# A change to a kernel

A Trainium2 kernel in Tile for eight cores. Each change is traced through the code before it is run; then its result is given, and at the end why.

## The inputs

From the reference program:

~~~python
D_MODEL = 1024
BATCH = 1
SEQ = 1024
DEPTH = 1
D_CONV = D_MODEL // 2
CONV_WIDTH = 31
M_INNER = D_MODEL // 2
M_HEADS = 4
M_HEAD_DIM = M_INNER // M_HEADS
QK_CONV_WIDTH = 4
CHUNK = 64
N_GROUPS = 4
E_PER_GROUP = 8
N_EXPERTS = N_GROUPS * E_PER_GROUP
TOP_K = 2
D_EXPERT = D_MODEL // 2
EXPERT_ROWS = 128
RMS_EPS = 1e-6
LN_EPS = 1e-5
IN_WIDTHS = (D_CONV, D_CONV, M_INNER, M_INNER, M_INNER, M_INNER, M_HEADS, M_HEADS, D_MODEL, D_MODEL)
D_IN = 2 * D_CONV + 4 * M_INNER + 2 * M_HEADS + 2 * D_MODEL
kernel_name = "hybrid_conformer_mlstm_hmoe_adaln"
_drawn_inputs = setup_float32
def setup_float32(seed: int = 0) -> dict:
    key = jax.random.key(0)
    ks = jax.random.split(key, 32)
    L, D = DEPTH, D_MODEL
    def nrm(k, shape, scale):
        return jax.random.normal(k, shape, jnp.float32) * scale
    b_if = jnp.concatenate([
        nrm(ks[6], (L, M_HEADS), 0.1),
        jnp.linspace(3.0, 6.0, M_HEADS, dtype=jnp.float32)[None, :] + nrm(ks[7], (L, M_HEADS), 0.1)], axis=-1)
    return {
        "x": nrm(ks[0], (BATCH, SEQ, D), 1.0),
        "c": nrm(ks[1], (BATCH, D), 1.0),
        "w_ada": nrm(ks[2], (L, D, 6 * D), 0.5 * D ** -0.5),
        "b_ada": nrm(ks[3], (L, 6 * D), 0.02),
        "g_norm1": 1.0 + nrm(ks[4], (L, D), 0.02),
        "w_in": nrm(ks[5], (L, D, D_IN), D ** -0.5),
        "b_if": b_if,
        "conv_dw_w": nrm(ks[8], (L, CONV_WIDTH, D_CONV), CONV_WIDTH ** -0.5),
        "conv_dw_b": nrm(ks[9], (L, D_CONV), 0.02),
        "conv_ln_g": 1.0 + nrm(ks[10], (L, D_CONV), 0.02),
        "conv_ln_b": nrm(ks[11], (L, D_CONV), 0.02),
        "w_conv_out": nrm(ks[12], (L, D_CONV, D), D_CONV ** -0.5),
        "qk_conv_w": nrm(ks[13], (L, QK_CONV_WIDTH, 2 * M_INNER), QK_CONV_WIDTH ** -0.5),
        "qk_conv_b": nrm(ks[14], (L, 2 * M_INNER), 0.02),
        "m_norm_g": 1.0 + nrm(ks[15], (L, M_INNER), 0.02),
        "w_m_out": nrm(ks[16], (L, M_INNER, D), M_INNER ** -0.5),
        "w_out": nrm(ks[17], (L, D, D), D ** -0.5),
        "g_norm2": 1.0 + nrm(ks[18], (L, D), 0.02),
        "w_rg": nrm(ks[19], (L, D, N_GROUPS), D ** -0.5),
        "b_rg": nrm(ks[20], (L, N_GROUPS), 0.01),
        "w_re": nrm(ks[21], (L, D, N_EXPERTS), D ** -0.5),
        "b_re": nrm(ks[22], (L, N_EXPERTS), 0.01),
        "w_e_gate": nrm(ks[23], (L, N_EXPERTS, D, D_EXPERT), D ** -0.5),
        "w_e_up": nrm(ks[24], (L, N_EXPERTS, D, D_EXPERT), D ** -0.5),
        "w_e_down": nrm(ks[25], (L, N_EXPERTS, D_EXPERT, D), D_EXPERT ** -0.5),
        "g_final": 1.0 + nrm(ks[26], (D,), 0.02),
    }
def setup_float32(seed=0):
    import zlib
    import numpy as np
    out = dict(_drawn_inputs(seed))
    spreads = {}
    factors = {'b_ada': 2.913,
     'g_norm1': 8.0,
     'conv_dw_b': 8.0,
     'conv_ln_g': 8.0,
     'conv_ln_b': 8.0,
     'qk_conv_b': 8.0,
     'm_norm_g': 8.0,
     'g_norm2': 5.55,
     'b_rg': 8.0,
     'b_re': 8.0,
     'g_final': 2.8}
    for name, (base, spread) in spreads.items():
        noise = np.random.default_rng([zlib.crc32(name.encode()), seed]).standard_normal(out[name].shape)
        drawn = base * np.exp(spread * noise) if base else spread * noise
        out[name] = __import__('jax').numpy.asarray(drawn.astype(out[name].dtype))
    for name, factor in factors.items():
        out[name] = (out[name] * factor).astype(out[name].dtype)
    return out
def setup_inputs():
    return {k: jnp.asarray(v).astype(jnp.bfloat16) for k, v in setup_float32(0).items()}
~~~

## The kernel

This version passes the check below. Parts that the changes do not touch are left out, as marked.

~~~python
import numpy as np
import concourse.bass as bass
from concourse import mybir
RG = [list(range(8))]
NEG = -1.0e30
NP = 2
def input_shard_spec():
    A = ("core_a", "core_b", "hbm")
    return {
        "w_ada": (None, None, A),
        "w_e_gate": (None, A, None, None),
        "w_e_up": (None, A, None, None),
        "w_e_down": (None, A, None, None),
    }
def _const_table():
    t = np.zeros((128, 384), np.float32)
    p = np.arange(128)
    t[:, 0:128] = np.eye(128)
    t[:, 128:256] = (p[:, None] <= p[None, :])
    t[:, 256:384] = (p[:, None] < p[None, :])
    return t
def _core_table():
# ... lines 23 to 38 left out
def kernel(tc, ins, outs):
    nc = tc.nc
    bf, f32, f16, fr = (mybir.dt.bfloat16, mybir.dt.float32, mybir.dt.float16, mybir.dt.float32r)
    i32, u32 = mybir.dt.int32, mybir.dt.uint32
    AF, OP, AX = mybir.ActivationFunctionType, mybir.AluOpType, mybir.AxisListType
    V, S, G, T = nc.vector, nc.scalar, nc.gpsimd, nc.tensor
    ds = bass.ds
    ctab = nc.inline_tensor(_const_table(), name="ctab")
    ptab = nc.inline_tensor(_core_table(), name="ptab")
    pid = nc.sync.partition_id()
    head = (pid >> 1).with_bounds(min_val=0, max_val=3)
    x, w_in = ins["x"], ins["w_in"]
    def bcast(ap, n):
        return ap.unsqueeze(len(ap.shape)).to_broadcast(list(ap.shape) + [n])
    def exch(o, i, pat, kind, **kw):
        with tc.collective(replica_groups=RG, shared_outs=[o], sems=1) as cc:
            (r,) = cc.sems
            inc = cc.remote_dma_broadcast_einops(o, i, remote_sem=r, **{kind: pat}, **kw)
            cc.wait_inc(r, inc, acquire=[o])
    with (
        tc.sbuf_pool(name="keep", bufs=1) as K,
        tc.psum_pool(name="ps", bufs=8) as PS,
        tc.tile_pool(name="dr", bufs=1, space=bass.MemoryType.DRAM) as DR,
    ):
        def ps(shape, dt, name):
            return PS.tile(shape, dt, name=name, tag="b")
        A = tc.sbuf_pool(name="pa", bufs=1)
        PA = A.__enter__()
        X_ = tc.sbuf_pool(name="px", bufs=1)
        PX = X_.__enter__()
        rows = PA.tile([128, 128], bf, name="rows")
        V.memset(rows[:], 0.0)
        def ld(dst, src, eng=None):
            return (eng or nc.sync).dma_start(out=dst, in_=src)
        r128 = lambda ap: ap.rearrange("(k p) -> k p", p=128)
        ld(rows[0:8, :], r128(ins["c"][0]))
        ct = K.tile([128, 384], f32, name="ct")
        ld(ct[:], ctab[:, :])
        wada = PX.tile([128, 8, 768], bf, name="wada")
# ... lines 78 to 90 left out
        pt = K.tile([128, 784], f32, name="pt")
        ld(pt[:], ptab[:, :, :][ds(pid, 1)].rearrange("o p f -> (o p) f"))
        dww = PA.tile([128, 64], bf, name="dww")
# ... lines 94 to 96 left out
        bif8 = PA.tile([128, 8], bf, name="bif8")
        ld(bif8[:], ins["b_if"][0:1, :].to_broadcast([128, 8]), nc.scalar)
        brt = PA.tile([128, 36], bf, name="brt")
        ld(brt[:, 0:4], ins["b_rg"][0:1, :].to_broadcast([128, 4]), nc.scalar)
        ld(brt[:, 4:36], ins["b_re"][0:1, :].to_broadcast([128, 32]), nc.scalar)
        xt = PX.tile([128, 8, 1024], bf, name="xt")
        for j in range(8):
            ld(xt[:, j, :], x[0][128 * j:128 * j + 128, :], nc.scalar if j % 2 else nc.sync)
        wr = PX.tile([128, 8, 840], bf, name="wr")
# ... lines 106 to 111 left out
        xo = K.tile([128, 1024], bf, name="xo")
        ld(xo[:], x[0][ds(pid * 128, 128), :])
        wrt_b = PA.tile([128, 8, 36], bf, name="wrt_b")
        ld(wrt_b[:, :, 0:4], ins["w_rg"][0].rearrange("(k p) c -> p k c", p=128))
        ld(wrt_b[:, :, 4:36], ins["w_re"][0].rearrange("(k p) c -> p k c", p=128))
        idf, tri, stri = ct[:, 0:128], ct[:, 128:256], ct[:, 256:384]
        idb = K.tile([128, 128], bf, name="idb")
        V.tensor_copy(idb[:], idf)
        ones_f = K.tile([128, 128], f32, name="ones_f")
        V.memset(ones_f[:], 1.0)
        nhf = K.tile([128, 8], f32, name="nhf")
        V.memset(nhf[:], -0.5)
        def rsq(out, ms, n=1):
            G.tensor_tensor(out, ms, nhf[:, 0:n], op=OP.pow)
        ones_r = K.tile([128, 128], fr, name="ones_r")
# ... lines 127 to 129 left out
        cols = K.tile([128, 128], f32, name="cols")
        V.tensor_copy(cols[:], pr[:])
        sc = PA.tile([128, 8], f32, name="sc")
        th = PA.tile([128, 8], f32, name="th")
# ... lines 134 to 136 left out
        cs = PA.tile([128, 8, 2], f16, name="cs")
        V.tensor_copy(cs[:, :, 0], sc[:])
        V.tensor_tensor(cs[:, :, 1], sc[:], cs[:, :, 0], op=OP.subtract)
        pm = ps([128, 6, 2], f32, "pm")
# ... lines 141 to 143 left out
        msend = K.tile([128, 6], f32, name="msend")
        mt = PA.tile([128, 6, 2], f32, name="mt")
        V.tensor_copy(mt[:], pm[:])
        V.tensor_tensor(msend[:], mt[:, :, 0], mt[:, :, 1], op=OP.add)
        mall = K.tile([128, 8, 6], f32, name="mall")
        exch(mall[:], msend[:], "R p f -> S p R f", "repeat")
        mod = K.tile([128, 48], f32, name="mod")
        V.tensor_tensor(mod[:], mall[:].rearrange("p r f -> p (r f)"), cols[:, 16:64], op=OP.add)
        bc = K.tile([128, 5, 8], f32, name="bc")
        a1 = K.tile([128, 8], f32, name="a1")
        V.scalar_tensor_tensor(a1[:], mod[:, 8:16], 1.0, cols[:, 8:16], op0=OP.add, op1=OP.mult)
        sh16 = K.tile([128, 8], f16, name="sh16")
# ... lines 156 to 161 left out
        ss = PA.tile([128, 8], f32, name="ss")
        junk = PX.tile([128, 1024], bf, name="junk")
        xT = PX.tile([128, 8, 1024], fr, name="xT")
# ... lines 165 to 170 left out
        ms = PA.tile([128, 8], f32, name="ms")
        V.tensor_scalar(ms[:], ss[:], 1.0 / 1024, 1e-6, op0=OP.mult, op1=OP.add)
        rstd = K.tile([128, 8], f32, name="rstd")
        rsq(rstd[:], ms[:], 8)
        std = PA.tile([128, 8], f32, name="std")
        V.tensor_tensor(std[:], ms[:], rstd[:], op=OP.mult)
        V.tensor_scalar(std[:], std[:], 1.0 / 128, None, op0=OP.mult)
        rbc = K.tile([128, 1024], f32, name="rbc")
        stdr = PX.tile([128, 1024], fr, name="stdr")
        for h in range(2):
            p1 = ps([128, 512], f32, "p1")
            p2 = ps([128, 512], f32, "p2")
            for j4 in range(4):
                j = 4 * h + j4
                dg = PA.tile([128, 128], f32, name="dg", bufs=2)
                V.tensor_scalar(dg[:], idf, rstd[:, j:j + 1], None, op0=OP.mult)
                T.matmul(p1[:, 128 * j4:128 * j4 + 128], ones_f[:], dg[:], start=True, stop=True)
                dr = PA.tile([128, 128], fr, name="dr", bufs=2)
# ... lines 189 to 192 left out
        wc = PX.tile([128, 8, 512], fr, name="wc")
        wt = PX.tile([128, 8, 452], fr, name="wt")
# ... lines 195 to 201 left out
        ifm = PA.tile([128, 8, 2, 4], f32, name="ifm")
        V.tensor_tensor(ifm[:], wr[:, :, 832:840].rearrange("p k (a b) -> p k a b", a=2),
                        pt[:, 4:12].rearrange("p (a b) -> p a b", a=2).unsqueeze(1).to_broadcast([128, 8, 2, 4]), op=OP.mult)
        ifs = PA.tile([128, 8, 2], f32, name="ifs")
        V.tensor_reduce(ifs[:], ifm[:], axis=AX.X, op=OP.add)
        ifb = PA.tile([128, 8, 2], bf, name="ifb")
# ... lines 208 to 211 left out
        shc = PX.tile([128, 512], fr, name="shc")
        sht = PX.tile([128, 452], fr, name="sht")
# ... lines 214 to 232 left out
        for g in range(2):
            raw = PA.tile([128, 1032], f16, name=f"raw{g}")
# ... lines 235 to 242 left out
        vt = K.tile([128, 8, 130], fr, name="vt")
        cst = K.tile([128, 2], f32, name="cst")
# ... lines 245 to 247 left out
        gsend = PA.tile([128, 8, 320], f16, name="gsend")
        ift = PA.tile([128, 8, 4], f32, name="ift")
        rhalf = PA.tile([128, 8], f32, name="rhalf")
# ... lines 251 to 259 left out
        grcv = K.tile([128, 8, 320], f16, name="grcv")
        exch(grcv[:], gsend[:], "R p S f -> S p R f", "rearrange")
        U = PA.tile([128, 1064], f16, name="U")
        V.memset(U[:, 0:33], 0.0)
        for h in range(2):
# ... lines 265 to 271 left out
            tb = PA.tile([128, 512], f32, name="tb", bufs=2)
            ta = PA.tile([128, 512], f32, name="ta", bufs=2)
# ... lines 274 to 279 left out
        Y_ = tc.sbuf_pool(name="py", bufs=1)
        PY = Y_.__enter__()
        pw = ps([128, 32], f32, "pw")
        dw2 = PY.tile([32, 128], bf, name="dw2")
        V.tensor_copy(dw2[:].rearrange("p (d c) -> p d c", d=2), dww[0:32, :].unsqueeze(1).to_broadcast([32, 2, 64]))
        T.matmul(pw[:], dw2[:], idb[0:32, 0:32], start=True, stop=True)
        wl = PY.tile([128, 32], f32, name="wl")
        V.tensor_scalar(wl[:], pw[:], 0.5, None, op0=OP.mult)
        wp = PY.tile([128, 16], f32, name="wp")
# ... lines 289 to 293 left out
        D = PY.tile([128, 16, 64], f16, name="D")
        G.tensor_tensor(D[0:64], idf[0:64, 0:64].unsqueeze(1).to_broadcast([64, 16, 64]), bcast(wp[0:64, :], 64), op=OP.mult)
        G.tensor_tensor(D[64:128], idf[64:128, 64:128].unsqueeze(1).to_broadcast([64, 16, 64]), bcast(wp[64:128, :], 64), op=OP.mult)
        onesb = PY.tile([128, 128], bf, name="onesb")
        V.memset(onesb[:], 1.0)
        bdw = PY.tile([128, 64], bf, name="bdw")
        V.memset(bdw[:], 0.0)
        ld(bdw[0:1, :], ins["conv_dw_b"][0].rearrange("(o c) -> o c", o=1)[:, ds(pid * 64, 64)])
        csend = PY.tile([128, 8, 64], f32, name="csend")
# ... lines 303 to 309 left out
        crcv = K.tile([128, 8, 64], f32, name="crcv")
        exch(crcv[:], csend[:], "R p S f -> S p R f", "rearrange")
        qT = K.tile([128, 512], f16, name="qT")
        kT = K.tile([128, 1024], f16, name="kT")
        for g in range(2):
            dq = PY.tile([128, 4, 128], f16, name="dq", bufs=2)
            G.tensor_tensor(dq[:], idf.unsqueeze(1).to_broadcast([128, 4, 128]), bcast(cols[:, 78 + 4 * g:82 + 4 * g], 128), op=OP.mult)
            for h in range(2):
# ... lines 318 to 322 left out
                else:
                    qs = PY.tile([128, 2, 2, 128], f32, name="qs", bufs=2)
                    S.activation(qs[:].rearrange("p a b c -> p (a b c)"), pq[:], AF.Silu, bias=cols[:, 76:77])
                    q0 = PY.tile([128, 2, 128], f32, name="q0", bufs=2)
# ... lines 327 to 329 left out
        bsel = PY.tile([128, 2, 4], f32, name="bsel")
        V.tensor_tensor(bsel[:], bif8[:].rearrange("p (a b) -> p a b", a=2), pt[:, 4:12].rearrange("p (a b) -> p a b", a=2), op=OP.mult)
        bia = PY.tile([128, 2], f32, name="bia")
        V.tensor_reduce(bia[:], bsel[:], axis=AX.X, op=OP.add)
        ig = PY.tile([128, 2, 8], f32, name="ig")
        V.tensor_tensor(ig[:].rearrange("p a j -> p j a"), ift[:, :, 0:2], ift[:, :, 2:4], op=OP.add)
        V.tensor_tensor(ig[:], ig[:], bcast(bia[:], 8), op=OP.add)
        ab = PY.tile([128, 8], f32, name="ab")
# ... lines 338 to 340 left out
        lf = PY.tile([128, 8], f32, name="lf")
# ... lines 342 to 345 left out
        Fs = PY.tile([8, 256], f32, name="Fs")
# ... lines 347 to 349 left out
        off = PY.tile([8, 1], f32, name="off")
        V.tensor_copy(off[:], po[:])
        F = PY.tile([8, 128], f32, name="F")
        V.tensor_scalar(F[:], Fs[:, 0:128], off[:], None, op0=OP.add)
        gr = PY.tile([8, 128], f32, name="gr")
        V.tensor_tensor(gr[:], Fs[:, 128:256], F[:], op=OP.subtract)
        cm = PY.tile([8, 128], f32, name="cm")
# ... lines 357 to 359 left out
        tm = PY.tile([8, 8], f32, name="tm")
        V.tensor_tensor(tm[:], ptm[:], tri[0:8, 0:8], op=OP.mult)
        tms = PY.tile([8, 8], f32, name="tms")
        sl = PY.tile([8, 8], f32, name="sl")
        V.tensor_scalar(sl[:], tri[0:8, 0:8], -1.0, 1.0, op0=OP.mult, op1=OP.add)
        V.tensor_tensor(tms[:], ptm[:], sl[:], op=OP.mult)
        pmx = PY.tile([8, 1], f32, name="pmx")
        V.tensor_reduce(pmx[:], tms[:], axis=AX.X, op=OP.max)
        nM = PY.tile([8, 128], f32, name="nM")
        V.tensor_scalar(nM[:], cm[:], pmx[:], -1.0, op0=OP.max, op1=OP.mult)
        nmt = PY.tile([8, 128], f32, name="nmt")
# ... lines 371 to 374 left out
        nmb = PY.tile([128, 512], f32, name="nmb")
# ... lines 376 to 379 left out
        gc = PY.tile([128, 12], f32, name="gc")
        V.tensor_copy(gc[:], pgc[:, 0:12])
        flo = PY.tile([128, 4], f32, name="flo")
        S.activation(flo[:], gc[:, 8:12], AF.Exp)
        dgA = PY.tile([128, 2, 512], f32, name="dgA")
# ... lines 385 to 387 left out
        P = PY.tile([128, 8, 512], fr, name="P")
        for s in range(8):
            i0 = s // 2
            n = 512 - 128 * i0
            pS = ps([128, 512], f32, "pS")
            T.matmul(pS[:, 0:n], kT[:, 128 * s:128 * s + 128], qT[:, 128 * i0:512], start=True, stop=True)
            E = PY.tile([128, 512], f32, name="E", bufs=3)
# ... lines 395 to 397 left out
            V.tensor_tensor(P[:, s, 0:n], pS[:, 0:n], E[:, 0:n], op=OP.mult)
        hs_ = PY.tile([128, 8, 128], f32, name="hs_")
        pav = [ps([128, 2, 130], f32, "pav") for _ in range(2)]
        for i in range(4):
            for s in range(2 * i + 2):
                o = 128 * (i - s // 2)
                T.matmul(pav[i // 2][:, i % 2, :], P[:, s, o:o + 128], vt[:, s, :], start=s == 0, stop=s == 2 * i + 1)
        den = PY.tile([128, 4], f32, name="den")
# ... lines 406 to 410 left out
        dpar = PY.tile([128, 2, 4], f32, name="dpar")
# ... lines 412 to 416 left out
        hrcv = K.tile([128, 8, 128], f32, name="hrcv")
        exch(hrcv[:], hs_[:], "R p S f -> S p R f", "rearrange")
        wrt = K.tile([128, 8, 36], f32, name="wrt")
        G.tensor_copy(wrt[:], wrt_b[:])
        brf = K.tile([128, 36], f32, name="brf")
# ... lines 422 to 424 left out
        B_ = tc.sbuf_pool(name="pb", bufs=1)
        PB = B_.__enter__()
        wfr = {}
        for nm, kt in (("w_conv_out", 4), ("w_m_out", 4), ("w_out", 8)):
            t = PB.tile([128, kt, 1024], fr, name="fr_" + nm)
            wfr[nm] = t
            src = ins[nm][0].rearrange("(k p) c -> p k c", p=128)
            for k in range(0, kt, 2):
                st = PB.tile([128, 2, 1024], bf, name="stg", bufs=2)
                ld(st[:], src[:, k:k + 2, :])
                G.tensor_copy(t[:, k:k + 2, :], st[:])
        rowt = PB.tile([128, 5, 1024], f32, name="rowt")
        for m in range(5):
            for h in range(2):
                pb = ps([128, 512], f32, "pb")
# ... lines 440 to 442 left out
                (S.copy if h else V.tensor_copy)(rowt[:, m, 512 * h:512 * h + 512], pb[:])
        def layer_stats(src, n, out, name):
            st = PB.tile([128, 6], f32, name="bn" + name, bufs=2)
            V.bn_stats(st[:], src)
            V.bn_aggr(out, st[:])
        mv = PB.tile([128, 2], f32, name="mv")
        layer_stats(crcv[:].rearrange("p r c -> p (r c)"), 512, mv[:], "c")
        rs = PB.tile([128, 1], f32, name="rs")
        V.tensor_scalar(rs[:], mv[:, 1:2], 1e-5, None, op0=OP.add)
        rsq(rs[:], rs[:])
        un = PB.tile([128, 512], f32, name="un")
        V.tensor_scalar(un[:], crcv[:].rearrange("p r c -> p (r c)"), mv[:, 0:1], rs[:], op0=OP.subtract, op1=OP.mult)
        pu = ps([128, 4, 128], f32, "pu")
        uT = PB.tile([128, 4, 128], fr, name="uT")
# ... lines 457 to 460 left out
        hm = PB.tile([128, 4, 128], f32, name="hm")
        hv = hrcv[:].rearrange("p (h a) c -> p h a c", a=2)
        V.tensor_tensor(hm[:], hv[:, :, 0, :], hv[:, :, 1, :], op=OP.add)
        mh = PB.tile([128, 4, 2], f32, name="mh")
        for h in range(4):
            layer_stats(hm[:, h, :], 128, mh[:, h, :], "h")
        rh = PB.tile([128, 4], f32, name="rh")
# ... lines 468 to 471 left out
        ho = PB.tile([128, 512], f32, name="ho")
# ... lines 473 to 475 left out
        hT = PB.tile([128, 4, 128], fr, name="hT")
        for k in range(4):
            T.transpose(ph[:, k, :], ho[:, 128 * k:128 * k + 128], idf)
        mg5 = PB.tile([128, 4], f32, name="mg5")
        V.tensor_scalar(mg5[:], cols[:, 72:76], 0.5, None, op0=OP.mult)
        V.tensor_tensor(hT[:], ph[:], bcast(mg5[:], 128), op=OP.mult)
        mg = PB.tile([128, 1024], f32, name="mg")
        for h in range(2):
# ... lines 484 to 487 left out
            t1 = PB.tile([128, 512], f32, name="t1", bufs=2)
# ... lines 489 to 493 left out
            t2 = PB.tile([128, 512], f32, name="t2", bufs=2)
# ... lines 495 to 497 left out
        mT = PB.tile([128, 8, 128], fr, name="mT")
# ... lines 499 to 503 left out
        x1 = K.tile([128, 1024], f32, name="x1")
        for h in range(2):
            hs = slice(512 * h, 512 * h + 512)
            py = ps([128, 512], f32, "py")
# ... lines 508 to 511 left out
        s2 = PB.tile([128, 1], f32, name="s2")
        jk = PB.tile([128, 1024], bf, name="jk")
# ... lines 514 to 516 left out
        h2 = PB.tile([128, 1024], f32, name="h2")
        V.scalar_tensor_tensor(h2[:], x1[:], s2[:], rowt[:, 1, :], op0=OP.mult, op1=OP.mult)
        V.tensor_tensor(h2[:], h2[:], rowt[:, 2, :], op=OP.add)
        h2b = PB.tile([128, 1024], bf, name="h2b")
        V.tensor_copy(h2b[:], h2[:])
        h2all = DR.tile([1024, 1024], bf, name="h2all")
        exch(h2all[:], h2b[:], "R p f -> S (R p) f", "repeat")
        h2T = PB.tile([128, 8, 128], f32, name="h2T")
# ... lines 525 to 532 left out
        lg = PB.tile([128, 36], f32, name="lg")
        V.tensor_tensor(lg[:], pl[:], brf[:], op=OP.add)
        gm = PB.tile([128, 1], f32, name="gm")
        V.tensor_reduce(gm[:], lg[:, 0:4], axis=AX.X, op=OP.max)
        oh = PB.tile([128, 4], f32, name="oh")
        V.tensor_scalar(oh[:], lg[:, 0:4], gm[:], None, op0=OP.is_equal)
        tg = PB.tile([128, 4], f32, name="tg")
        V.tensor_scalar(tg[:], lg[:, 0:4], gm[:], None, op0=OP.subtract)
        S.activation(tg[:], tg[:], AF.Tanh, scale=0.5)
        tq = PB.tile([128, 4], f32, name="tq")
# ... lines 543 to 545 left out
        pg = PB.tile([128, 1], f32, name="pg")
        V.tensor_reduce(pg[:], tg[:], axis=AX.X, op=OP.add)
        V.reciprocal(pg[:], pg[:])
        pen = PB.tile([128, 4], f32, name="pen")
        V.tensor_scalar(pen[:], oh[:], -1.0, -NEG, op0=OP.add, op1=OP.mult)
        lm = PB.tile([128, 4, 8], f32, name="lm")
# ... lines 552 to 554 left out
        m8 = PB.tile([128, 8], f32, name="m8")
        V.max(m8[:], lmf)
        dd = PB.tile([128, 2], f32, name="dd")
# ... lines 558 to 562 left out
        e1 = PB.tile([128, 32], f32, name="e1")
        e2 = PB.tile([128, 32], f32, name="e2")
        V.tensor_scalar(e1[:], lmf, m8[:, 0:1], dd[:, 0:1], op0=OP.is_equal, op1=OP.mult)
        V.tensor_scalar(e2[:], lmf, m8[:, 1:2], dd[:, 1:2], op0=OP.is_equal, op1=OP.mult)
        rsend = PB.tile([128, 8, 4], f32, name="rsend")
        V.tensor_tensor(rsend[:].rearrange("p s e -> p (s e)"), e1[:], e2[:], op=OP.add)
        rw = K.tile([128, 8, 4], f32, name="rw")
        exch(rw[:], rsend[:], "R p S f -> S p R f", "rearrange")
        gtb = K.tile([128, 2, 1024], f32, name="gtb")
        G.tensor_copy(gtb[:], rowt[:, 3:5, :])
        B_.__exit__(None, None, None)
        C_ = tc.sbuf_pool(name="pc", bufs=1)
        PC = C_.__enter__()
        iot = PC.tile([128, 1024], f32, name="iot")
        G.iota(iot[:], pattern=[[1, 1024]], base=0, channel_multiplier=0, allow_small_or_imprecise_dtypes=True)
        tokv = PC.tile([128, 8, 2], f32, name="tokv")
        G.iota(tokv[:, :, 0], pattern=[[1, 8]], base=0, channel_multiplier=0, allow_small_or_imprecise_dtypes=True)
        G.iota(tokv[:, :, 1], pattern=[[0, 8]], base=0, channel_multiplier=1, allow_small_or_imprecise_dtypes=True)
        ind = PC.tile([128, 8, 4], f32, name="ind")
        V.tensor_scalar(ind[:], rw[:], 0.0, None, op0=OP.is_gt)
        ce = PC.tile([128, 8, 4], f32, name="ce")
        V.memset(ce[:, 0, :], 0.0)
        for j in range(1, 8):
            V.tensor_tensor(ce[:, j, :], ce[:, j - 1, :], ind[:, j - 1, :], op=OP.add)
        prk = ps([128, 32], f32, "prk")
        T.matmul(prk[:], stri, ind[:].rearrange("p j e -> p (j e)"), start=True, stop=False)
        T.matmul(prk[:], ones_f[:], ce[:].rearrange("p j e -> p (j e)"), start=False, stop=True)
        rk = PC.tile([128, 32], f32, name="rk")
        V.scalar_tensor_tensor(rk[:], prk[:], 1.0, ind[:].rearrange("p j e -> p (j e)"), op0=OP.add, op1=OP.mult)
        V.tensor_scalar(rk[:], rk[:], -1.0, None, op0=OP.add)
        tw = PC.tile([128, 8, 4, 4], bf, name="tw")
        V.tensor_copy(tw[:, :, :, 0:2], tokv[:].unsqueeze(2).to_broadcast([128, 8, 4, 2]))
        V.tensor_copy(tw[:, :, :, 2], rw[:])
        V.tensor_tensor(tw[:, :, :, 3], rw[:], tw[:, :, :, 2], op=OP.subtract)
        NE = 4 * NP
        wts = []
        for e in range(4):
            wg = PC.tile([128, 8, 512], bf, name="wg", bufs=2)
            ld(wg[:], ins["w_e_gate"][0, e].rearrange("(k p) f -> p k f", p=128))
            wu = PC.tile([128, 8, 512], bf, name="wu", bufs=2)
            ld(wu[:], ins["w_e_up"][0, e].rearrange("(k p) f -> p k f", p=128))
            wd = PC.tile([128, 4, 1024], bf, name="wd", bufs=2)
            ld(wd[:], ins["w_e_down"][0, e].rearrange("(k p) f -> p k f", p=128))
            wts.append((wg, wu, wd))
        ys = PC.tile([128, NE, 1024], bf, name="ys")
        sct = PC.tile([128, NE, 1024], bf, name="sct")
        for e in range(4):
            wg, wu, wd = wts[e]
            for b in range(NP):
                q = e * NP + b
                oh_ = PC.tile([128, 8, 128], bf, name="oh_", bufs=2)
                for j in range(8):
                    V.tensor_scalar(oh_[:, j, :], iot[:, 128 * b:128 * b + 128], rk[:, 4 * j + e:4 * j + e + 1], None, op0=OP.is_equal)
                pid_ = ps([128, 4], f32, "pid_")
                for j in range(8):
                    T.matmul(pid_[:], oh_[:, j, :], tw[:, j, e, :], start=j == 0, stop=j == 7)
                sl4 = PC.tile([128, 4], f32, name="sl4", bufs=2)
                V.tensor_copy(sl4[:], pid_[:])
                idx = PC.tile([128, 2], f32, name="idx", bufs=2)
                V.scalar_tensor_tensor(idx[:, 0:1], sl4[:, 0:1], 128.0, sl4[:, 1:2], op0=OP.mult, op1=OP.add)
                V.tensor_tensor(idx[:, 1:2], sl4[:, 2:3], sl4[:, 3:4], op=OP.add)
                iu = PC.tile([128, 1], u32, name="iu", bufs=2)
                V.tensor_copy(iu[:], idx[:, 0:1])
                V.tensor_scalar(sct[:, q, :], iot[:], idx[:, 0:1], None, op0=OP.is_equal)
                xg = PC.tile([128, 1024], bf, name="xg", bufs=2)
                G.indirect_dma_start(out=xg[:], out_offset=None, in_=h2all[:], in_offset=bass.IndirectOffsetOnAxis(ap=iu[:, 0:1], axis=0))
                pxg = ps([128, 8, 128], bf, "pxg")
                for k in range(8):
                    T.transpose(pxg[:, k, :], xg[:, 128 * k:128 * k + 128], idb[:])
                xgT = PC.tile([128, 8, 128], bf, name="xgT", bufs=2)
                V.tensor_copy(xgT[:], pxg[:])
                pg_ = ps([128, 4, 128], f32, "pg_")
                pu_ = ps([128, 4, 128], f32, "pu_")
                for (w, p_) in ((wg, pg_), (wu, pu_)):
                    for f in range(4):
                        for k in range(8):
                            T.matmul(p_[:, f, :], w[:, k, 128 * f:128 * f + 128], xgT[:, k, :], start=k == 0, stop=k == 7)
                sg = PC.tile([128, 4, 128], f32, name="sg", bufs=2)
                S.activation(sg[:], pg_[:], AF.Silu)
                hb = PC.tile([128, 4, 128], bf, name="hb", bufs=2)
                V.tensor_tensor(hb[:], sg[:], pu_[:], op=OP.mult)
                for h in range(2):
                    pd = ps([128, 512], f32, "pd")
                    for f in range(4):
                        T.matmul(pd[:], hb[:, f, :], wd[:, f, 512 * h:512 * h + 512], start=f == 0, stop=f == 3)
                    S.activation(ys[:, q, 512 * h:512 * h + 512], pd[:], AF.Copy, scale=idx[:, 1:2])
        ysend = PC.tile([128, 8, 1024], bf, name="ysend")
        for j in range(8):
            for h in range(2):
                pcm = ps([128, 512], f32, "pcm")
                for q in range(NE):
                    T.matmul(pcm[:], sct[:, q, 128 * j:128 * j + 128], ys[:, q, 512 * h:512 * h + 512], start=q == 0, stop=q == NE - 1)
                (S.copy if h else V.tensor_copy)(ysend[:, j, 512 * h:512 * h + 512], pcm[:])
        yr = PC.tile([128, 8, 1024], bf, name="yr")
        exch(yr[:], ysend[:], "R p S f -> S p R f", "rearrange")
        x2 = PC.tile([128, 1024], f32, name="x2")
# ... lines 659 to 665 left out
        s3 = PC.tile([128, 1], f32, name="s3")
        jk2 = PC.tile([128, 1024], bf, name="jk2")
# ... lines 668 to 670 left out
        ob = PC.tile([128, 1024], bf, name="ob")
        V.scalar_tensor_tensor(ob[:], x2[:], s3[:], gtb[:, 1, :], op0=OP.mult, op1=OP.mult)
        oall = PC.tile([128, 8, 1024], bf, name="oall")
        exch(oall[:], ob[:], "R p f -> S p R f", "repeat")
        ld(outs[0][0].rearrange("(r p) d -> p r d", p=128), oall[:])
        C_.__exit__(None, None, None)
~~~

## The check

Each version is built for the chip and then run in the instruction-level simulator with its race detector on. The run must end, and the outputs must be finite and agree with the reference within bounds. A version can fail by a data race, a semaphore race, a deadlock, NaN or inf, wrong values, a read of memory that it has not written, or a refusal by the build. The simulator fills memory that was never written with NaN and refuses most reads of bytes that still belong to an earlier tile. Tile gives a tile its slot at its first write; tiles of one tag take their slots in the order in which the code first writes them, while other ready work may be reordered; a deadlock over slots is found when the kernel is built.

## Change 1, to the kernel above

~~~diff
--- before.py
+++ after.py
@@ -3,14 +3,11 @@
 from concourse import mybir
 RG = [list(range(8))]
 NEG = -1.0e30
-NP = 2
+CAP = 256
 def input_shard_spec():
     A = ("core_a", "core_b", "hbm")
     return {
         "w_ada": (None, None, A),
-        "w_e_gate": (None, A, None, None),
-        "w_e_up": (None, A, None, None),
-        "w_e_down": (None, A, None, None),
     }
 def _const_table():
     t = np.zeros((128, 384), np.float32)
@@ -277,8 +274,34 @@
             V.scalar_tensor_tensor(U[0:64, 32 + 512 * h:544 + 512 * h], tb[0:64, :], 1.0, ta[0:64, :], op0=OP.add, op1=OP.mult)
             V.scalar_tensor_tensor(U[64:128, 33 + 512 * h:545 + 512 * h], tb[64:128, :], 1.0, ta[64:128, :], op0=OP.add, op1=OP.mult)
         X_.__exit__(None, None, None)
+        W_ = tc.sbuf_pool(name="pw", bufs=1, side="right")
+        PW = W_.__enter__()
+        F_ = tc.sbuf_pool(name="pf", bufs=1, side="right")
+        PF = F_.__enter__()
         Y_ = tc.sbuf_pool(name="py", bufs=1)
         PY = Y_.__enter__()
+        wfr = {}
+        for nm, kt in (("w_conv_out", 4), ("w_m_out", 4), ("w_out", 8)):
+            t = PF.tile([128, kt, 1024], fr, name="fr_" + nm)
+            wfr[nm] = t
+            src = ins[nm][0].rearrange("(k p) c -> p k c", p=128)
+            for k in range(kt):
+                st = PY.tile([128, 1024], bf, name="stg", bufs=3)
+                ld(st[:], src[:, k, :])
+                G.tensor_copy(t[:, k, :], st[:])
+        wts = []
+        def load_expert(pool, e):
+            out = []
+            for nm, key, kt, n in (("wg", "w_e_gate", 8, 512), ("wu", "w_e_up", 8, 512), ("wd", "w_e_down", 4, 1024)):
+                t = pool.tile([128, kt, n], bf, name=f"{nm}{e}")
+                src = ins[key][0][ds(pid + 8 * e, 1)].rearrange("o (k p) f -> p (o k) f", p=128)
+                for h in range(2):
+                    sl = slice(h * kt // 2, (h + 1) * kt // 2)
+                    ld(t[:, sl, :], src[:, sl, :])
+                out.append(t)
+            wts.append(out)
+        for e in range(1):
+            load_expert(PW, e)
         pw = ps([128, 32], f32, "pw")
         dw2 = PY.tile([32, 128], bf, name="dw2")
         V.tensor_copy(dw2[:].rearrange("p (d c) -> p d c", d=2), dww[0:32, :].unsqueeze(1).to_broadcast([32, 2, 64]))
@@ -309,6 +332,11 @@
         S.copy(csend[:], pcv[:])
         crcv = K.tile([128, 8, 64], f32, name="crcv")
         exch(crcv[:], csend[:], "R p S f -> S p R f", "rearrange")
+        ybuf = DR.tile([1024, 1024], bf, name="ybuf")
+        zt = PY.tile([128, 1024], bf, name="zt")
+        G.memset(zt[:], 0.0)
+        for j in range(8):
+            ld(ybuf[128 * j:128 * j + 128, :], zt[:])
         qT = K.tile([128, 512], f16, name="qT")
         kT = K.tile([128, 1024], f16, name="kT")
         for g in range(2):
@@ -385,23 +413,23 @@
         for a in range(2):
             V.tensor_tensor(dgA[:, a, :].rearrange("p (i t) -> p i t", i=4), nmb[:].rearrange("p (i t) -> p i t", i=4),
                             pt[:, 12 + 128 * a:140 + 128 * a].unsqueeze(1).to_broadcast([128, 4, 128]), op=OP.add)
-        P = PY.tile([128, 8, 512], fr, name="P")
+        P = [PY.tile([128, 512 - 128 * (q // 2)], fr, name=f"P{q}") for q in range(8)]
         for s in range(8):
             i0 = s // 2
             n = 512 - 128 * i0
             pS = ps([128, 512], f32, "pS")
             T.matmul(pS[:, 0:n], kT[:, 128 * s:128 * s + 128], qT[:, 128 * i0:512], start=True, stop=True)
-            E = PY.tile([128, 512], f32, name="E", bufs=3)
+            E = PY.tile([128, 512], f32, name="E", bufs=2)
             S.activation(E[:, 0:128], dgA[:, s % 2, 128 * i0:128 * i0 + 128], AF.Exp, bias=gc[:, s:s + 1])
             if n > 128:
                 S.activation(E[:, 128:n], nmb[:, 128 * i0 + 128:512], AF.Exp, bias=gc[:, s:s + 1])
-            V.tensor_tensor(P[:, s, 0:n], pS[:, 0:n], E[:, 0:n], op=OP.mult)
+            V.tensor_tensor(P[s][:], pS[:, 0:n], E[:, 0:n], op=OP.mult)
         hs_ = PY.tile([128, 8, 128], f32, name="hs_")
         pav = [ps([128, 2, 130], f32, "pav") for _ in range(2)]
         for i in range(4):
             for s in range(2 * i + 2):
                 o = 128 * (i - s // 2)
-                T.matmul(pav[i // 2][:, i % 2, :], P[:, s, o:o + 128], vt[:, s, :], start=s == 0, stop=s == 2 * i + 1)
+                T.matmul(pav[i // 2][:, i % 2, :], P[s][:, o:o + 128], vt[:, s, :], start=s == 0, stop=s == 2 * i + 1)
         den = PY.tile([128, 4], f32, name="den")
         for a in range(2):
             V.tensor_copy(den[:, 2 * a:2 * a + 2], pav[a][:, :, 128])
@@ -424,23 +452,15 @@
         A.__exit__(None, None, None)
         B_ = tc.sbuf_pool(name="pb", bufs=1)
         PB = B_.__enter__()
-        wfr = {}
-        for nm, kt in (("w_conv_out", 4), ("w_m_out", 4), ("w_out", 8)):
-            t = PB.tile([128, kt, 1024], fr, name="fr_" + nm)
-            wfr[nm] = t
-            src = ins[nm][0].rearrange("(k p) c -> p k c", p=128)
-            for k in range(0, kt, 2):
-                st = PB.tile([128, 2, 1024], bf, name="stg", bufs=2)
-                ld(st[:], src[:, k:k + 2, :])
-                G.tensor_copy(t[:, k:k + 2, :], st[:])
-        rowt = PB.tile([128, 5, 1024], f32, name="rowt")
+        rowt = PB.tile([128, 3, 1024], f32, name="rowt")
+        gtb = K.tile([128, 2, 1024], f32, name="gtb")
         for m in range(5):
             for h in range(2):
                 pb = ps([128, 512], f32, "pb")
                 for k4 in range(4):
                     k = 4 * h + k4
                     T.matmul(pb[:, 128 * k4:128 * k4 + 128], bc[:, m, k:k + 1].to_broadcast([128, 128]), idf, start=True, stop=True)
-                (S.copy if h else V.tensor_copy)(rowt[:, m, 512 * h:512 * h + 512], pb[:])
+                (S.copy if h else V.tensor_copy)((rowt[:, m] if m < 3 else gtb[:, m - 3])[:, 512 * h:512 * h + 512], pb[:])
         def layer_stats(src, n, out, name):
             st = PB.tile([128, 6], f32, name="bn" + name, bufs=2)
             V.bn_stats(st[:], src)
@@ -565,96 +585,139 @@
         V.tensor_scalar(e1[:], lmf, m8[:, 0:1], dd[:, 0:1], op0=OP.is_equal, op1=OP.mult)
         V.tensor_scalar(e2[:], lmf, m8[:, 1:2], dd[:, 1:2], op0=OP.is_equal, op1=OP.mult)
         rsend = PB.tile([128, 8, 4], f32, name="rsend")
-        V.tensor_tensor(rsend[:].rearrange("p s e -> p (s e)"), e1[:], e2[:], op=OP.add)
+        V.tensor_tensor(rsend[:].rearrange("p s e -> p e s"), e1[:].rearrange("p (e s) -> p e s", e=4), e2[:].rearrange("p (e s) -> p e s", e=4), op=OP.add)
         rw = K.tile([128, 8, 4], f32, name="rw")
         exch(rw[:], rsend[:], "R p S f -> S p R f", "rearrange")
-        gtb = K.tile([128, 2, 1024], f32, name="gtb")
-        G.tensor_copy(gtb[:], rowt[:, 3:5, :])
         B_.__exit__(None, None, None)
-        C_ = tc.sbuf_pool(name="pc", bufs=1)
+        F_.__exit__(None, None, None)
+        C_ = tc.sbuf_pool(name="pc", bufs=1, side="right")
         PC = C_.__enter__()
-        iot = PC.tile([128, 1024], f32, name="iot")
+        for e in range(1, 4):
+            load_expert(PC, e)
+        M_ = tc.sbuf_pool(name="pm", bufs=1)
+        PC = M_.__enter__()
+        iot = PC.tile([128, 1024], f16, name="iot")
         G.iota(iot[:], pattern=[[1, 1024]], base=0, channel_multiplier=0, allow_small_or_imprecise_dtypes=True)
-        tokv = PC.tile([128, 8, 2], f32, name="tokv")
-        G.iota(tokv[:, :, 0], pattern=[[1, 8]], base=0, channel_multiplier=0, allow_small_or_imprecise_dtypes=True)
-        G.iota(tokv[:, :, 1], pattern=[[0, 8]], base=0, channel_multiplier=1, allow_small_or_imprecise_dtypes=True)
-        ind = PC.tile([128, 8, 4], f32, name="ind")
+        ce = PC.tile([128, 4], f32, name="ce")
+        G.iota(ce[:], pattern=[[CAP, 4]], base=1, channel_multiplier=0, allow_small_or_imprecise_dtypes=True)
+        ones_b = PC.tile([128, 128], bf, name="ones_b")
+        V.memset(ones_b[:], 1.0)
+        stri_b = PC.tile([128, 128], bf, name="stri_b")
+        V.tensor_copy(stri_b[:], stri)
+        tw = PC.tile([128, 8, 5], bf, name="tw")
+        G.iota(tw[:, :, 0], pattern=[[1, 8]], base=0, channel_multiplier=0, allow_small_or_imprecise_dtypes=True)
+        G.iota(tw[:, :, 1], pattern=[[0, 8]], base=0, channel_multiplier=1, allow_small_or_imprecise_dtypes=True)
+        G.memset(tw[:, :, 4], 1.0)
+        ind = PC.tile([128, 8, 4], bf, name="ind")
         V.tensor_scalar(ind[:], rw[:], 0.0, None, op0=OP.is_gt)
-        ce = PC.tile([128, 8, 4], f32, name="ce")
-        V.memset(ce[:, 0, :], 0.0)
-        for j in range(1, 8):
-            V.tensor_tensor(ce[:, j, :], ce[:, j - 1, :], ind[:, j - 1, :], op=OP.add)
-        prk = ps([128, 32], f32, "prk")
-        T.matmul(prk[:], stri, ind[:].rearrange("p j e -> p (j e)"), start=True, stop=False)
-        T.matmul(prk[:], ones_f[:], ce[:].rearrange("p j e -> p (j e)"), start=False, stop=True)
-        rk = PC.tile([128, 32], f32, name="rk")
-        V.scalar_tensor_tensor(rk[:], prk[:], 1.0, ind[:].rearrange("p j e -> p (j e)"), op0=OP.add, op1=OP.mult)
-        V.tensor_scalar(rk[:], rk[:], -1.0, None, op0=OP.add)
-        tw = PC.tile([128, 8, 4, 4], bf, name="tw")
-        V.tensor_copy(tw[:, :, :, 0:2], tokv[:].unsqueeze(2).to_broadcast([128, 8, 4, 2]))
-        V.tensor_copy(tw[:, :, :, 2], rw[:])
-        V.tensor_tensor(tw[:, :, :, 3], rw[:], tw[:, :, :, 2], op=OP.subtract)
-        NE = 4 * NP
-        wts = []
-        for e in range(4):
-            wg = PC.tile([128, 8, 512], bf, name="wg", bufs=2)
-            ld(wg[:], ins["w_e_gate"][0, e].rearrange("(k p) f -> p k f", p=128))
-            wu = PC.tile([128, 8, 512], bf, name="wu", bufs=2)
-            ld(wu[:], ins["w_e_up"][0, e].rearrange("(k p) f -> p k f", p=128))
-            wd = PC.tile([128, 4, 1024], bf, name="wd", bufs=2)
-            ld(wd[:], ins["w_e_down"][0, e].rearrange("(k p) f -> p k f", p=128))
-            wts.append((wg, wu, wd))
-        ys = PC.tile([128, NE, 1024], bf, name="ys")
-        sct = PC.tile([128, NE, 1024], bf, name="sct")
-        for e in range(4):
-            wg, wu, wd = wts[e]
-            for b in range(NP):
-                q = e * NP + b
-                oh_ = PC.tile([128, 8, 128], bf, name="oh_", bufs=2)
-                for j in range(8):
-                    V.tensor_scalar(oh_[:, j, :], iot[:, 128 * b:128 * b + 128], rk[:, 4 * j + e:4 * j + e + 1], None, op0=OP.is_equal)
-                pid_ = ps([128, 4], f32, "pid_")
-                for j in range(8):
-                    T.matmul(pid_[:], oh_[:, j, :], tw[:, j, e, :], start=j == 0, stop=j == 7)
-                sl4 = PC.tile([128, 4], f32, name="sl4", bufs=2)
-                V.tensor_copy(sl4[:], pid_[:])
-                idx = PC.tile([128, 2], f32, name="idx", bufs=2)
-                V.scalar_tensor_tensor(idx[:, 0:1], sl4[:, 0:1], 128.0, sl4[:, 1:2], op0=OP.mult, op1=OP.add)
-                V.tensor_tensor(idx[:, 1:2], sl4[:, 2:3], sl4[:, 3:4], op=OP.add)
-                iu = PC.tile([128, 1], u32, name="iu", bufs=2)
-                V.tensor_copy(iu[:], idx[:, 0:1])
-                V.tensor_scalar(sct[:, q, :], iot[:], idx[:, 0:1], None, op0=OP.is_equal)
-                xg = PC.tile([128, 1024], bf, name="xg", bufs=2)
-                G.indirect_dma_start(out=xg[:], out_offset=None, in_=h2all[:], in_offset=bass.IndirectOffsetOnAxis(ap=iu[:, 0:1], axis=0))
-                pxg = ps([128, 8, 128], bf, "pxg")
-                for k in range(8):
-                    T.transpose(pxg[:, k, :], xg[:, 128 * k:128 * k + 128], idb[:])
-                xgT = PC.tile([128, 8, 128], bf, name="xgT", bufs=2)
-                V.tensor_copy(xgT[:], pxg[:])
-                pg_ = ps([128, 4, 128], f32, "pg_")
-                pu_ = ps([128, 4, 128], f32, "pu_")
-                for (w, p_) in ((wg, pg_), (wu, pu_)):
-                    for f in range(4):
-                        for k in range(8):
-                            T.matmul(p_[:, f, :], w[:, k, 128 * f:128 * f + 128], xgT[:, k, :], start=k == 0, stop=k == 7)
-                sg = PC.tile([128, 4, 128], f32, name="sg", bufs=2)
-                S.activation(sg[:], pg_[:], AF.Silu)
-                hb = PC.tile([128, 4, 128], bf, name="hb", bufs=2)
-                V.tensor_tensor(hb[:], sg[:], pu_[:], op=OP.mult)
-                for h in range(2):
-                    pd = ps([128, 512], f32, "pd")
-                    for f in range(4):
-                        T.matmul(pd[:], hb[:, f, :], wd[:, f, 512 * h:512 * h + 512], start=f == 0, stop=f == 3)
-                    S.activation(ys[:, q, 512 * h:512 * h + 512], pd[:], AF.Copy, scale=idx[:, 1:2])
-        ysend = PC.tile([128, 8, 1024], bf, name="ysend")
+        prk = ps([128, 9, 4], f32, "prk")
+        T.matmul(prk[:, 0:8, :], stri_b[:], ind[:], start=True, stop=False)
+        for j in range(7):
+            T.matmul(prk[:, j + 1:8, :], ones_b[:], ind[:, j, :].unsqueeze(1).to_broadcast([128, 7 - j, 4]), start=False, stop=j == 6)
         for j in range(8):
-            for h in range(2):
-                pcm = ps([128, 512], f32, "pcm")
-                for q in range(NE):
-                    T.matmul(pcm[:], sct[:, q, 128 * j:128 * j + 128], ys[:, q, 512 * h:512 * h + 512], start=q == 0, stop=q == NE - 1)
-                (S.copy if h else V.tensor_copy)(ysend[:, j, 512 * h:512 * h + 512], pcm[:])
+            T.matmul(prk[:, 8, :], ones_b[:], ind[:, j, :], start=j == 0, stop=j == 7)
+        rks = PC.tile([128, 9, 4], f32, name="rks")
+        V.tensor_copy(rks[:], prk[:])
+        wtok = PC.tile([128, 8], f32, name="wtok")
+        V.tensor_reduce(wtok[:], rw[:], axis=AX.X, op=OP.add)
+        V.tensor_copy(tw[:, :, 2], wtok[:])
+        V.tensor_tensor(tw[:, :, 3], wtok[:], tw[:, :, 2], op=OP.subtract)
+        cn = PC.tile([1, 9], f32, name="cn")
+        V.tensor_scalar(cn[:, 0:4], rks[0:1, 8, :], 128.0, float(CAP), op0=OP.max, op1=OP.min)
+        V.tensor_scalar(cn[:, 4:8], rks[0:1, 8, :], 128.0, 510.0, op0=OP.is_gt, op1=OP.mult)
+        V.tensor_scalar(cn[:, 4:8], cn[:, 4:8], 2.0, None, op0=OP.add)
+        V.tensor_reduce(cn[:, 8:9], rks[0:1, 8, :], axis=AX.X, op=OP.max)
+        cni = PC.tile([1, 9], i32, name="cni")
+        V.tensor_copy(cni[:], cn[:])
+        R0 = [T.shape_register(e) for e in range(4)]
+        R1 = [T.shape_register(4 + e) for e in range(4)]
+        PEe = [mybir.EngineType.PE]
+        def moe_pass(first):
+            t0 = PC.tile([128, 8, 4], f32, name="t0")
+            slot = PC.tile([128, 8], f32, name="slot")
+            t1_ = PC.tile([128, 8, 4], f32, name="t1_")
+            V.tensor_scalar(t0[:], rks[:, 0:8, :], float(CAP), None, op0=OP.is_lt)
+            if not first:
+                V.tensor_scalar(t1_[:], rks[:, 0:8, :], 0.0, None, op0=OP.is_ge)
+                V.tensor_tensor(t0[:], t0[:], t1_[:], op=OP.mult)
+            V.tensor_tensor(t0[:], t0[:], ind[:], op=OP.mult)
+            V.tensor_tensor(t1_[:], rks[:, 0:8, :], ce[:].unsqueeze(1).to_broadcast([128, 8, 4]), op=OP.add)
+            V.tensor_tensor(t0[:], t0[:], t1_[:], op=OP.mult)
+            V.tensor_reduce(slot[:], t0[:], axis=AX.X, op=OP.add)
+            V.tensor_scalar(slot[:], slot[:], -1.0, None, op0=OP.add)
+            oh = PC.tile([128, 8, 4 * CAP], bf, name="oh")
+            for j in range(8):
+                V.tensor_scalar(oh[:, j, :], iot[:], slot[:, j:j + 1], None, op0=OP.is_equal)
+            iug = PC.tile([128, 2, 4], u32, name="iug")
+            ius = PC.tile([128, 2, 4], u32, name="ius")
+            wsl = PC.tile([128, 2, 4], f32, name="wsl")
+            for b in range(2):
+                pid_ = ps([128, 4, 5], f32, "pid_")
+                for e in range(4):
+                    q = 2 * e + b
+                    for j in range(8):
+                        T.matmul(pid_[:, e, :], oh[:, j, 128 * q:128 * q + 128], tw[:, j, :], start=j == 0, stop=j == 7)
+                sl = PC.tile([128, 4, 5], f32, name="sl", bufs=2)
+                V.tensor_copy(sl[:], pid_[:])
+                ix = PC.tile([128, 4], f32, name="ix", bufs=2)
+                V.scalar_tensor_tensor(ix[:], sl[:, :, 0], 128.0, sl[:, :, 1], op0=OP.mult, op1=OP.add)
+                V.tensor_copy(iug[:, b, :], ix[:])
+                V.tensor_tensor(wsl[:, b, :], sl[:, :, 2], sl[:, :, 3], op=OP.add)
+                V.tensor_scalar(ix[:], ix[:], 2048.0, None, op0=OP.add)
+                V.scalar_tensor_tensor(ix[:], sl[:, :, 4], -2048.0, ix[:], op0=OP.mult, op1=OP.add)
+                V.tensor_copy(ius[:, b, :], ix[:])
+            if first:
+                for e in range(4):
+                    n0 = nc.values_load(cni[0:1, e:e + 1], engines=PEe, min_val=128, max_val=CAP)
+                    n1 = nc.values_load(cni[0:1, 4 + e:5 + e], engines=PEe, min_val=2, max_val=512)
+                    T.move_shape([R0[e], R1[e]], [[(1, n0)], [(1, n1)]])
+            for e in range(4):
+                wg, wu, wd = wts[e]
+                xgT = PC.tile([128, 8, CAP], bf, name="xgT", bufs=2)
+                for b in range(2):
+                    xg = PC.tile([128, 1024], bf, name="xg", bufs=3)
+                    G.indirect_dma_start(out=xg[:], out_offset=None, in_=h2all[:], in_offset=bass.IndirectOffsetOnAxis(ap=iug[:, b, e:e + 1], axis=0))
+                    pxg = ps([128, 8, 128], bf, "pxg")
+                    for k in range(8):
+                        T.transpose(pxg[:, k, :], xg[:, 128 * k:128 * k + 128], idb[:])
+                    (S.copy if b else V.tensor_copy)(xgT[:, :, 128 * b:128 * b + 128], pxg[:])
+                def dyn(ap, r, on):
+                    return ap.shape_from_register(r) if first and on else ap
+                hb = PC.tile([128, 4, CAP], bf, name="hb", bufs=2)
+                for f2 in range(2):
+                    pg_ = ps([128, 2, CAP], f32, "pg_")
+                    pu_ = ps([128, 2, CAP], f32, "pu_")
+                    for (w, p_) in ((wg, pg_), (wu, pu_)):
+                        for f in range(2):
+                            fo = 128 * (2 * f2 + f)
+                            for k in range(8):
+                                T.matmul(dyn(p_[:, f, :], R0[e], k), w[:, k, fo:fo + 128], dyn(xgT[:, k, :], R0[e], k), start=k == 0, stop=k == 7)
+                    sg = PC.tile([128, 2, CAP], f32, name="sg", bufs=2)
+                    S.activation(sg[:], pg_[:], AF.Silu)
+                    V.tensor_tensor(hb[:, 2 * f2:2 * f2 + 2, :], sg[:], pu_[:], op=OP.mult)
+                for b in range(2):
+                    ys = PC.tile([128, 1024], bf, name="ys", bufs=3)
+                    for h in range(2):
+                        pd = ps([128, 512], f32, "pd")
+                        for f in range(4):
+                            T.matmul(dyn(pd[:], R1[e], b * f), hb[:, f, 128 * b:128 * b + 128], dyn(wd[:, f, 512 * h:512 * h + 512], R1[e], b * f), start=f == 0, stop=f == 3)
+                        if h:
+                            S.activation(ys[:, 512:1024], pd[:], AF.Copy, scale=wsl[:, b, e:e + 1])
+                        else:
+                            V.tensor_scalar(ys[:, 0:512], pd[:], wsl[:, b, e:e + 1], None, op0=OP.mult)
+                    i = G.indirect_dma_start(out=ybuf[:], out_offset=bass.IndirectOffsetOnAxis(ap=ius[:, b, e:e + 1], axis=0),
+                                             in_=ys[:], in_offset=None, bounds_check=1023, oob_is_err=False)
+        moe_pass(True)
+        npass = nc.values_load(cni[0:1, 8:9], min_val=0, max_val=1024)
+        with tc.If(npass > CAP):
+            with tc.For_i(CAP, npass, CAP):
+                V.tensor_scalar(rks[:, 0:8, :], rks[:, 0:8, :], -float(CAP), None, op0=OP.add)
+                moe_pass(False)
+        M_.__exit__(None, None, None)
+        D_ = tc.sbuf_pool(name="pd", bufs=1)
+        PC = D_.__enter__()
         yr = PC.tile([128, 8, 1024], bf, name="yr")
-        exch(yr[:], ysend[:], "R p S f -> S p R f", "rearrange")
+        exch(yr[:], ybuf[:].rearrange("(s p) f -> p s f", p=128), "R p S f -> S p R f", "rearrange")
         x2 = PC.tile([128, 1024], f32, name="x2")
         for h in range(2):
             hs = slice(512 * h, 512 * h + 512)
@@ -673,4 +736,6 @@
         oall = PC.tile([128, 8, 1024], bf, name="oall")
         exch(oall[:], ob[:], "R p f -> S p R f", "repeat")
         ld(outs[0][0].rearrange("(r p) d -> p r d", p=128), oall[:])
+        D_.__exit__(None, None, None)
         C_.__exit__(None, None, None)
+        W_.__exit__(None, None, None)
~~~

### Trace

1. Hunks in order.
- `NP` becomes `CAP = 256`. The three expert weights lose their shard spec.
- Right-side pools `pw` and `pf` open, and the `fr_` weights move from `PB` to `PF` through `stg` (bufs=3). `load_expert` fills `wg0`, `wu0`, `wd0`.
- DRAM tile `ybuf` is zeroed from `zt`.
- `P` becomes eight tiles, and `E` drops to bufs=2.
- `rowt` shrinks to 3 rows, and `gtb` is filled directly.
- `rsend` is permuted, and `F_` closes before `C_` opens.
- The MoE part is rewritten: `prk` [128,9,4], `oh`, PE shape registers, gather, scatter into `ybuf`, and an `If`/`For_i` overflow path.
- `yr` is now exchanged from `ybuf`, and pools `pm` and `pd` are added.

2. Expert ownership. `ds(pid + 8 * e, 1)` gives core c experts c, c+8, c+16 and c+24 out of the 32, so `e` is the group and the core is the member. `rsend` "p s e -> p e s" receives `e1` split as (e s) with e=4, so element 8e+s lands at [s, e]. After the exchange `rw[p, R, e]` is token 128R+p for expert pid+8e. The shapes agree: [1,1024,512] becomes [128,8,512] and [1,512,1024] becomes [128,4,1024]. Halves are 0:4 and 4:8, or 0:2 and 2:4. Removing the spec matches the full index range.

3. Can one token have two experts on one core? The penalty `pen` confines the top two to one group, and two different experts of one group have different s, hence different cores. `slot`, the sum over e, therefore has at most one nonzero term. Scatter rows are unique within a core.

4. Ranks. `prk[:, 0:8, :]` starts with `stri_b`, giving for each row the count of earlier rows in its block. Trip j=0 adds block 0's total to columns 1..7 with a [128,7,4] operand; j=3 adds to 4..7; j=6 adds to 7 only and stops. Then `prk[:, 8, :]` opens with start=True in the same bank. Does that destroy the ranks? The Trainium skill's PSUM page says the first-matmul flag clears bits and not data over the bank, and the rank group has already ended. The copy to `rks` gets both. All operands are bf16 zeros and ones, accumulated in fp32.

5. Slots. `ce` holds 1, 257, 513, 769. A token with rank 5 in e=2 has (5+513)-1 = 517; an unrouted token has -1, which matches no `iot` entry. `iot` in f16 holds 0..1023 exactly. `q = 2 * e + b` at e=2, b=0 selects columns 512..639, the first block of expert 2; the last, q=7, is 896..1023.

6. Indices. `tw` columns are j, p, weight high part, weight remainder, and 1. All five are written before the first `pid_` matmul: 0, 1 and 4 by GPSIMD, 2 and 3 by the two V lines after `wtok`. For a used slot, `ix` is 128j+p, and `ius` is ix+2048-2048 = ix. For an empty slot, `iug` is 0 and `ius` is 2048, past `bounds_check=1023` with `oob_is_err=False`, so it is skipped. The four `pid_` groups run one after another in one bank, so no open sum is cut.

7. Dynamic shapes. `cn[0:4]` is the count clipped to 128..256; `cn[4:8]` is 0·510+2 = 2 or 512. These agree with the declared bounds of `values_load`. With a count of 70, n0=128: k=0 is static and writes all 256 columns, while k=1..7 add to 128. Columns 128..255 hold a finite partial sum, so nothing unwritten reaches Silu. For b=1, f=0 is static and f=1..3 add 2 columns; those rows have weight 0 and are skipped by the scatter. With a count of 200, n0=200 and n1=512, and slots up to 199 are complete. For b=0, `b * f` is 0 and everything is static. `pg_` is 2·256·4 = 2048 bytes, one bank; f=0 finishes all k before f=1's start. `move_shape` stands on PE, the engine whose matmuls use R0 and R1, ahead of them in the code.

8. `ybuf` order. Zeros are written by eight loads and later by eight scatters through the same DRAM tile, then read by `exch`. The Trainium skill's DMA page warns that one queue does not order dependent DMAs and that a completion wait is needed. All the accesses name tile `ybuf`, so dependency tracking emits those waits, including between overlapping scatters. Source view "(s p) f -> p s f" is [128,8,1024], matching "R p S f", with the same token layout as the old `ysend`.

9. Overflow. `For_i(CAP, npass, CAP)` runs only above 256; each trip subtracts 256 from `rks`, and the is_ge and is_lt tests select the next window. The earlier version covered 256 rows per expert and agreed with the reference, so the branch is probably not entered.

10. Space in the tightest phase, from printed tiles padded to 32 bytes: K 45568, PA 23520, PY 49984 (`P` 10240, `E` 4096, `stg` 6144), PW 24576, PF 65536. The total is 209184 against about 208 KiB (about 212,800), so about 3,600 remain; unseen tiles would reduce that. The MoE phase has 45568+24576+73728 plus about 49 KB in `pm`, near 193 KB. The pool order is a stack on each side: right W, F, then W, C; left K, A, Y, then B, M, D.

11. Slices of `P`. P[s] has width 512-128(s//2); o = 128(i-s//2). For i=3, s=0, o=384 in width 512; s=7 gives o=0 in width 128; i=1, s=2 gives 0. All stay inside and were written by the same-width V line.

12. Remaining. `gtb` rows 0 and 1 come from m=3 and 4; printed later uses of `rowt` are rows 1 and 2. `PC` in `moe_pass` is bound at call time to the `pm` pool. PSUM tag "b" has 8 slots; one expert's consecutive tiles are written and drained in code order. `xg` and `ys` have 3 slots with readers that follow at once. `_core_table` is partly left out and is unaltered by the diff.

13. Weighing. No certain fault emerged. The residual risks are the builder's treatment of shape registers, the narrow space margin, and a DRAM source for the remote broadcast. The riskiest new access is the reading of PSUM columns that the dynamic matmuls skip; it is closed by the static k=0 matmul from `dyn(..., R0[e], k)`. The forecast is a pass.

Verdict before the run: it passes the check (chance of passing: 73 in 100).

### Result

The version passed the check.

## Why change 1 passed

A near version read memory that it had not written, or went out of bounds:

~~~text
concourse.bass_interp.WorkerFailure: Worker process crashed during simulation: 1 (exit code 1), 2 (exit code 1), 3 (exit code 1), 4 (exit code 1), 5 (exit code 1), 6 (exit code 1), 7 (exit code 1), 8 (exit code 1)
Worker 1 raised RuntimeError: Attempt to read data for psum tensor pg__1741 (id: 83) accessed memory that's potentially conflicting with
- pmT_1374 (line 61, id: 75)
(The other workers' errors are in this exception's `raised`, and on stderr.)
~~~

From that version to this one:

~~~diff
--- before.py
+++ after.py
@@ -682,6 +682,6 @@
                         T.transpose(pxg[:, k, :], xg[:, 128 * k:128 * k + 128], idb[:])
                     (S.copy if b else V.tensor_copy)(xgT[:, :, 128 * b:128 * b + 128], pxg[:])
-                def dyn(ap, r):
-                    return ap.shape_from_register(r) if first else ap
+                def dyn(ap, r, on):
+                    return ap.shape_from_register(r) if first and on else ap
                 hb = PC.tile([128, 4, CAP], bf, name="hb", bufs=2)
                 for f2 in range(2):
@@ -692,5 +692,5 @@
                             fo = 128 * (2 * f2 + f)
                             for k in range(8):
-                                T.matmul(dyn(p_[:, f, :], R0[e]), w[:, k, fo:fo + 128], dyn(xgT[:, k, :], R0[e]), start=k == 0, stop=k == 7)
+                                T.matmul(dyn(p_[:, f, :], R0[e], k), w[:, k, fo:fo + 128], dyn(xgT[:, k, :], R0[e], k), start=k == 0, stop=k == 7)
                     sg = PC.tile([128, 2, CAP], f32, name="sg", bufs=2)
                     S.activation(sg[:], pg_[:], AF.Silu)
@@ -700,7 +700,6 @@
                     for h in range(2):
                         pd = ps([128, 512], f32, "pd")
-                        d = (lambda ap: dyn(ap, R1[e])) if b else (lambda ap: ap)
                         for f in range(4):
-                            T.matmul(d(pd[:]), hb[:, f, 128 * b:128 * b + 128], d(wd[:, f, 512 * h:512 * h + 512]), start=f == 0, stop=f == 3)
+                            T.matmul(dyn(pd[:], R1[e], b * f), hb[:, f, 128 * b:128 * b + 128], dyn(wd[:, f, 512 * h:512 * h + 512], R1[e], b * f), start=f == 0, stop=f == 3)
                         if h:
                             S.activation(ys[:, 512:1024], pd[:], AF.Copy, scale=wsl[:, b, e:e + 1])
~~~

The easiest place to break was the PSUM region that the register-shaped matmuls leave out. With fewer than 256 tokens for an expert, `R0[e]` holds between 128 and 255, so a shaped matmul writes only that many columns of `p_[:, f, :]`, while `S.activation(sg[:], pg_[:], AF.Silu)` reads all 256.

In this version `dyn(..., R0[e], k)` returns the plain operand at k=0. That first matmul, with `start=k == 0`, writes all 256 columns; k=1 to 7 add only to the leading ones. The tail holds a finite partial sum belonging to empty slots, whose scatter index 2048 exceeds `bounds_check=1023`. Likewise `b * f` is 0 at f=0, so `pd` is filled whole even when `R1[e]` is 2.

The near version shaped every k through `dyn(p_[:, f, :], R0[e])`. Its message names a read of `pg__1741` meeting `pmT_1374`. All PSUM tiles made through `ps` share `tag="b"`, so the unwritten tail still belonged to that earlier tile; the reader is likely the Silu activation, the first reader of `pg_`. The deciding rule comes from the message and the stated check: most reads of bytes that still belong to an earlier tile are refused. The near version's `pd` lines, shaped for b=1, had the same gap; that run stopped before showing it.

The trace in hindsight. The forecast was right; step 7 decided it, with the correct mechanism: k=0 writes 256 columns, later k add to `n0`. Its example recounts: 70 gives 128, 200 gives 200 and 512.

Step 12 holds too: `pg_` and `pu_` are both filled before `sg` and `hb` drain them, but they are filled and drained in the order of the code, and the tag has 8 slots.

Step 10 rested on unseen tiles, step 8 on dependency tracking for `ybuf`, and step 9 guessed that the overflow branch is not entered. The pass settles space, the shape registers' build and the DRAM-source exchange in the simulator; whether the overflow branch ran is not shown, and no chip run is shown.

To carry over. When matmuls take a runtime shape but the reader of their PSUM tile takes the full shape, check that every column read has been written through that tile, as the static first matmul of each group ensures here, and that the partial columns are discarded afterwards.
